# Attention: row-max fold reworked to one transpose matmul, a masked spread over four rows, and a wider score contraction

A Trainium2 kernel in raw Bass, reviewed for correctness before it was run.

## The reference

~~~python
import jax, jax.numpy as jnp
from jax import lax
import numpy as np
D_MODEL = 1024
BATCH = 1
SEQ = 2048
DEPTH = 1
GRID_W = 64
CTX_LEN = 256
HEAD_DIM = 64
N_Q_HEADS = 8
N_KV_HEADS = 2
GQA_GROUP = N_Q_HEADS // N_KV_HEADS
ATTN_W = N_Q_HEADS * HEAD_DIM
KV_W = N_KV_HEADS * HEAD_DIM
N_FOURIER_GROUPS = 4
FOURIER_GROUP_W = 128
FOURIER_W = N_FOURIER_GROUPS * FOURIER_GROUP_W
D_MIX = ATTN_W + FOURIER_W
ROPE_FREQS = HEAD_DIM // 4
ROPE_THETA = 10000.0
Q_BLOCK = 128
EPS = 1e-6
Q0 = 0
K0 = Q0 + ATTN_W
V0 = K0 + KV_W
GA0 = V0 + KV_W
F0 = GA0 + ATTN_W
GF0 = F0 + FOURIER_W
D_IN = GF0 + FOURIER_W
kernel_name = 'hybrid_fourier_gqa_dit_block'
def rmsnorm(x, g):
    xf = x.astype(jnp.float32)
    y = xf * lax.rsqrt(jnp.mean(xf * xf, axis=-1, keepdims=True) + EPS)
    return (y * g.astype(jnp.float32)).astype(x.dtype)
def modulation(cond, w_mod, b_mod):
    m = jax.nn.silu(cond) @ w_mod + b_mod
    shift, scale, gate = jnp.split(m, 3, axis=-1)
    return shift, scale, gate
def axial_rope_tables(rows):
    row = jnp.repeat(jnp.arange(rows, dtype=jnp.float32), GRID_W)
    col = jnp.tile(jnp.arange(GRID_W, dtype=jnp.float32), rows)
    inv = ROPE_THETA ** (-jnp.arange(ROPE_FREQS, dtype=jnp.float32) / ROPE_FREQS)
    ang = jnp.stack([row[:, None] * inv, col[:, None] * inv], axis=1)
    return jnp.cos(ang)[:, None], jnp.sin(ang)[:, None]
def apply_axial_rope(t, cos, sin):
    b, n, h, _ = t.shape
    tf = t.astype(jnp.float32).reshape(b, n, h, 2, 2, ROPE_FREQS)
    t1, t2 = tf[..., 0, :], tf[..., 1, :]
    out = jnp.stack([t1 * cos - t2 * sin, t2 * cos + t1 * sin], axis=-2)
    return out.reshape(b, n, h, HEAD_DIM).astype(t.dtype)
def split_heads(t, n_heads):
    return t.reshape(t.shape[0], t.shape[1], n_heads, HEAD_DIM)
def blocked_gqa(q, k, v):
    b, n = q.shape[:2]
    nb = n // Q_BLOCK
    qb = (q * HEAD_DIM ** -0.5).reshape(b, nb, Q_BLOCK, N_KV_HEADS, GQA_GROUP, HEAD_DIM)
    qb = jnp.moveaxis(qb, 1, 0)
    def one_block(qblk):
        s = jnp.einsum('bqkgd,bskd->bkgqs', qblk, k, preferred_element_type=jnp.float32)
        p = jax.nn.softmax(s.astype(jnp.float32), axis=-1).astype(v.dtype)
        return jnp.einsum('bkgqs,bskd->bqkgd', p, v)
    ob = lax.map(one_block, qb)
    return jnp.moveaxis(ob, 0, 1).reshape(b, n, ATTN_W)
def fourier_mix(u, w_f):
    b, n, _ = u.shape
    ug = u.reshape(b, n, N_FOURIER_GROUPS, FOURIER_GROUP_W).astype(jnp.float32)
    z = jnp.fft.fft2(ug, axes=(1, 3), norm='ortho').real.astype(u.dtype)
    y = jnp.einsum('bngc,gcd->bngd', z, w_f)
    return y.reshape(b, n, FOURIER_W)
def gated_merge(p, attn_out, w_f, w_o):
    ga = p[..., GA0:F0]
    fu = p[..., F0:GF0]
    gf = p[..., GF0:D_IN]
    y = jnp.concatenate([attn_out * jax.nn.silu(ga), fourier_mix(fu, w_f) * jax.nn.silu(gf)], axis=-1)
    return y @ w_o
def setup_inputs(seed: int = 0) -> dict:
    key = jax.random.key(seed)
    ks = jax.random.split(key, 13)
    f32 = jnp.float32
    x = jax.random.normal(ks[0], (BATCH, SEQ, D_MODEL), f32)
    c = jax.random.normal(ks[1], (BATCH, D_MODEL), f32)
    ctx = jax.random.normal(ks[2], (BATCH, CTX_LEN, D_MODEL), f32)
    c_ctx = 0.5 * jax.random.normal(ks[3], (D_MODEL,), f32)
    norm_g = 1.0 + 0.02 * jax.random.normal(ks[4], (DEPTH, D_MODEL), f32)
    w_mod = 0.5 * D_MODEL ** -0.5 * jax.random.normal(ks[5], (DEPTH, D_MODEL, 3 * D_MODEL), f32)
    b_mod = 0.01 * jax.random.normal(ks[6], (DEPTH, 3 * D_MODEL), f32)
    w_in = D_MODEL ** -0.5 * jax.random.normal(ks[7], (DEPTH, D_MODEL, D_IN), f32)
    q_g = 1.0 + 0.02 * jax.random.normal(ks[8], (DEPTH, HEAD_DIM), f32)
    k_g = 1.0 + 0.02 * jax.random.normal(ks[9], (DEPTH, HEAD_DIM), f32)
    w_f = FOURIER_GROUP_W ** -0.5 * jax.random.normal(ks[10], (DEPTH, N_FOURIER_GROUPS, FOURIER_GROUP_W, FOURIER_GROUP_W), f32)
    w_o = D_MIX ** -0.5 * jax.random.normal(ks[11], (DEPTH, D_MIX, D_MODEL), f32)
    final_g = 1.0 + 0.02 * jax.random.normal(ks[12], (D_MODEL,), f32)
    return {'x': x, 'c': c, 'ctx': ctx, 'c_ctx': c_ctx, 'norm_g': norm_g, 'w_mod': w_mod, 'b_mod': b_mod,
            'w_in': w_in, 'q_g': q_g, 'k_g': k_g, 'w_f': w_f, 'w_o': w_o, 'final_g': final_g}
def reference(x, c, ctx, c_ctx, norm_g, w_mod, b_mod, w_in, q_g, k_g, w_f, w_o, final_g):
    rows = x.shape[1] // GRID_W
    cos, sin = axial_rope_tables(rows)
    for l in range(DEPTH):
        shift, scale, gate = modulation(c, w_mod[l], b_mod[l])
        shift_c, scale_c, gate_c = modulation(c_ctx, w_mod[l], b_mod[l])
        h = rmsnorm(x, norm_g[l]) * (1 + scale[:, None]) + shift[:, None]
        hc = rmsnorm(ctx, norm_g[l]) * (1 + scale_c) + shift_c
        update_ctx = l + 1 < DEPTH
        if update_ctx:
            pc = hc @ w_in[l]
            pc_kv = pc[..., K0:GA0]
        else:
            pc_kv = hc @ w_in[l][:, K0:GA0]
        k_ctx = rmsnorm(split_heads(pc_kv[..., :KV_W], N_KV_HEADS), k_g[l])
        v_ctx = split_heads(pc_kv[..., KV_W:], N_KV_HEADS)
        p = h @ w_in[l]
        q = apply_axial_rope(rmsnorm(split_heads(p[..., Q0:K0], N_Q_HEADS), q_g[l]), cos, sin)
        k = apply_axial_rope(rmsnorm(split_heads(p[..., K0:V0], N_KV_HEADS), k_g[l]), cos, sin)
        v = split_heads(p[..., V0:GA0], N_KV_HEADS)
        attn = blocked_gqa(q, jnp.concatenate([k, k_ctx], axis=1), jnp.concatenate([v, v_ctx], axis=1))
        x_new = x + gate[:, None] * gated_merge(p, attn, w_f[l], w_o[l])
        if update_ctx:
            qc = rmsnorm(split_heads(pc[..., Q0:K0], N_Q_HEADS), q_g[l])
            attn_c = blocked_gqa(qc, k_ctx, v_ctx)
            ctx = ctx + gate_c * gated_merge(pc, attn_c, w_f[l], w_o[l])
        x = x_new
    return rmsnorm(x, final_g)
_drawn_inputs = setup_inputs
def setup_inputs(seed=0):
    import zlib
    import numpy as np
    out = dict(_drawn_inputs(seed))
    spreads = {}
    factors = {'ctx': 8.0,
     'c_ctx': 8.0,
     'norm_g': 8.0,
     'b_mod': 8.0,
     'q_g': 8.0,
     'k_g': 8.0,
     'final_g': 2.89}
    for name, (base, spread) in spreads.items():
        noise = np.random.default_rng([zlib.crc32(name.encode()), seed]).standard_normal(out[name].shape)
        drawn = base * np.exp(spread * noise) if base else spread * noise
        out[name] = __import__('jax').numpy.asarray(drawn.astype(out[name].dtype))
    for name, factor in factors.items():
        out[name] = (out[name] * factor).astype(out[name].dtype)
    return out
~~~

## The kernel before

This version passed the check below.

Parts that the change does not touch are left out, as marked.

~~~python
import concourse.bass as bass
from concourse import mybir
from contextlib import ExitStack
F32 = mybir.dt.float32
F32R = mybir.dt.float32r
ALU = mybir.AluOpType
ACT = mybir.ActivationFunctionType
X_AXIS = mybir.AxisListType.X
P = 128
D = 1024
KD = D // P
SEQ = 2048
CTX = 256
TT = SEQ // P
KEYS = SEQ + CTX
KT = KEYS // P
HD = 64
HQ = 8
HKV = 2
HN = HQ + HKV
ATTN_W = HQ * HD
KV_W = HKV * HD
QKV_W = ATTN_W + 2 * KV_W
GA0 = QKV_W
F0 = GA0 + ATTN_W
FOUR_W = 512
GF0 = F0 + FOUR_W
GROUPS = 4
REST_W = ATTN_W + 2 * FOUR_W
MT = REST_W // P
QB = 512
NQB = SEQ // QB
NB = HQ * NQB
EPS = 1e-6
RADIX = 4
SUB = SEQ // RADIX
SUBT = SUB // P
CH = 2 * P
NCH = REST_W // CH
M_ORDER = (4, 5, 6, 7, 0, 1, 2, 3, 8, 9, 10, 11)
C_ORDER = tuple(m // 2 for m in M_ORDER[::2])
# ... lines 42 to 55 left out
def x_norm(nc, dve, k, s, slot):
    dve.wait_ge(k.s_sum, s + 1)
    nc.vector.tensor_scalar(k.stat_eps[slot][:], k.stat[slot][:], 1.0 / D, EPS, ALU.mult, ALU.add).then_inc(k.s_eps, 1)
    dve.wait_ge(k.s_rstd, s + 1)
    for e in range(2):
# ... lines 61 to 63 left out
def project_qkv(nc, k, d):
    with ExitStack() as ctx:
        def sb(name, shape, dt=F32):
            return ctx.enter_context(nc.sbuf_tensor(name, shape, dt))
        def ps(name, shape):
            return ctx.enter_context(nc.psum_tensor(name, shape, F32))
        W = 2 * P
        VECS = 5 * KD
# ... lines 72 to 104 left out
        S = k.sem
# ... lines 106 to 132 left out
        PAIR_N = TT // 2
# ... lines 134 to 195 left out
        def _(pool):
            def head_gain(t, slot, is_ctx=False):
# ... lines 198 to 202 left out
                nc.gpsimd.tensor_tensor(qk_g[:, h0:h1, :].rearrange("p h d -> p (h d)"),
                                        qkv[slot][:, h0 * HD:h1 * HD], k.head_bc[:, h0 * HD:h1 * HD],
                                        ALU.mult).then_inc(s_g, 1)
                pool.wait_ge(s_hmean, t + 1)
                nc.gpsimd.tensor_tensor(hrstd[:, h0:h1], hstat[:, h0:h1], k.minus_half[:, h0:h1],
# ... lines 208 to 232 left out
        def _(act):
# ... lines 234 to 264 left out
            def double_heads(t, is_ctx=False):
                h0, h1 = heads(is_ctx)
                act.wait_ge(s_r, t + 1)
                nc.scalar.activation(qk_rot[:, h0:h1, 1, :], qk_rot[:, h0:h1, 0, :], ACT.Copy).then_inc(s_dup, 1)
            def qk_hi(t, slot, key0, uses=None):
                act.wait_ge(s_tr, t + 1)
                if uses is not None:
# ... lines 272 to 274 left out
                nc.scalar.activation(k.k_hi2[:, :, bass.ds(key0, P)], tr_ps[2][:, 0:HKV, :],
                                     ACT.Copy).then_inc(s_trhi, 1)
            act.dma_start(k.ident[:], d["ident"]).then_inc(s_ident, 16)
            for i, rows in enumerate((d["c"][0], d["c_ctx"], d["b_mod"][0, 0:2 * D], d["norm_g"][0])):
                lo = (0, 1, 2, 4)[i] * KD
                act.dma_start(vec_rows[lo:lo + rows.shape[0] // P, :],
                              rows.rearrange("(k p) -> k p", p=P)).then_inc(s_vec_in, 16)
            act.wait_ge(s_vec, 1)
            act.wait_ge(s_pad, 1)
# ... lines 284 to 320 left out
        def _(dve):
            dve.sem_inc(s_hst[0], 32)
            dve.sem_inc(s_hst[1], 32)
            def h_split(s, slot, uses=None, s_prev_tiles=None):
                dve.wait_ge(s_h, s * 4 + 6)
                if uses is not None:
# ... lines 327 to 331 left out
                nc.vector.tensor_tensor(h_lo[slot][:], h[:], h_hi[slot][:].bitcast(F32), ALU.subtract).then_inc(s_hsplit, 1)
            def head_norm(t, slot, key_tile, rope=None):
                is_ctx = rope is None
                h0, h1 = heads(is_ctx)
# ... lines 336 to 341 left out
                if not is_ctx or t:
                    dve.wait_ge(s_hrstd, t)
                nc.vector.reduce_sum(hstat[:, h0:h1], qk_sq[:, h0:h1, :], X_AXIS).then_inc(s_hsum, 1)
                dve.wait_ge(s_vhi, t + 1)
                nc.vector.tensor_tensor(v_hl[:, :, HD:P], v, v_hl[:, :, 0:HD].bitcast(F32), ALU.subtract).then_inc(s_v, 1)
                dve.wait_ge(s_hsum, t + 1)
                nc.vector.tensor_scalar(hstat[:, h0:h1], hstat[:, h0:h1], 1.0 / HD, EPS, ALU.mult,
                                        ALU.add).then_inc(s_hmean, 1)
                dve.wait_ge(s_g, t + 1)
                dve.wait_ge(s_hrstd, t + 1)
                if is_ctx:
# ... lines 353 to 355 left out
                    nc.vector.tensor_tensor(qk_rot[:, h0:h1, 0, :], qk_g[:, h0:h1, :],
                                            hrstd[:, h0:h1].unsqueeze(2).broadcast_to([P, n, HD]),
                                            ALU.mult).then_inc(s_n, 1)
                    dve.wait_ge(s_n, t + 1)
                    dve.sem_inc(s_r, 1)
                    return
                nc.vector.tensor_tensor(qk_n[:], qk_g[:], hrstd[:].unsqueeze(2).broadcast_to([P, HN, HD]),
                                        ALU.mult).then_inc(s_n, 1)
                tslot, e, loads = rope
                dve.wait_ge(s_table[tslot], loads * 32)
                dve.wait_ge(s_n, t + 1)
                nc.vector.tensor_tensor(qk_sin[:], qk_n[:], sin_t[tslot][:, e:e + 1, :].broadcast_to([P, HN, HD]), ALU.mult)
                nc.vector.tensor_tensor(qk_n[:], qk_n[:], cos_t[tslot][:, e:e + 1, :].broadcast_to([P, HN, HD]),
                                        ALU.mult).then_inc(s_c, 1)
                dve.wait_ge(s_c, t + 1)
                dve.wait_ge(s_tr, t)
                def half(buf, n_half):
                    return buf.rearrange("p h (a f) -> p h a f", a=2)[:, :, :, n_half * HD // 4:(n_half + 1) * HD // 4]
                rot = qk_rot[:, :, 0, :]
                nc.vector.tensor_tensor(half(rot, 0), half(qk_n[:], 0), half(qk_sin[:], 1), ALU.subtract)
                nc.vector.tensor_tensor(half(rot, 1), half(qk_n[:], 1), half(qk_sin[:], 0), ALU.add).then_inc(s_r, 1)
            def qk_lo(t, slot, key0, is_ctx=False):
                dve.wait_ge(s_trhi, t + 1)
                if not is_ctx:
                    for g in range(2):
                        lo = q_hilo[slot][HD:P, 4 * g:4 * g + 4, :]
                        nc.vector.tensor_tensor(lo, tr_ps[g][HD:P], lo.bitcast(F32), ALU.subtract)
                nc.vector.tensor_tensor(k.k_lo1[0:HD, :, bass.ds(key0, P)], tr_ps[2][0:HD, 0:HKV, :],
                                        k.k_hi2[0:HD, :, bass.ds(key0, P)].bitcast(F32), ALU.subtract).then_inc(s_trlo, 1)
            nc.vector.memset(cond_pad[:], 0.0).then_inc(s_pad, 1)
            nc.vector.memset(k.zero_one[:, 0:HD].bitcast(F32), 0.0)
            nc.vector.memset(k.zero_one[:, HD:P].bitcast(F32), 1.0)
            nc.vector.memset(k.k_lo1[HD:HD + 1, :, :].bitcast(F32), 1.0)
            dve.wait_ge(s_cond, 1)
            nc.vector.tensor_copy(vec_cols[:], vec_ps).then_inc(s_vecsb, 1)
            x_norm(nc, dve, k, 0, 0)
            x_norm(nc, dve, k, 1, 1)
            dve.wait_ge(s_vecsb, 1)
            dve.wait_ge(s_cols, 1)
            for g, out in enumerate((k.shift, k.scale)):
                bias = vec_cols[:, (2 + g) * KD:(3 + g) * KD].rearrange("p (h f) -> p h f", h=2)
                for side in range(2):
                    cols = col_ps[:, :, 2 * g * 32:2 * (g + 1) * 32].rearrange("p f (h r) -> p h f r", h=2)
                    last = nc.vector.tensor_tensor(out[:, side, :].rearrange("p (h f) -> p h f", h=2),
                                                   cols[:, :, :, side], bias, ALU.add)
            last.then_inc(s_scale, 1)
            dve.wait_ge(s_scale, 1)
            for side in range(2):
                last = nc.vector.scalar_tensor_tensor(k.scale[:, side, :], k.scale[:, side, :], 1.0,
                                                      vec_cols[:, 4 * KD:5 * KD], ALU.add, ALU.mult)
            last.then_inc(s_gated, 1)
            dve.wait_ge(s_whi, 1)
# ... lines 408 to 414 left out
            nc.vector.tensor_scalar(k.head_bc[:, 0:ATTN_W].rearrange("p (h d) -> p h d", d=HD),
                                    gain_rows[:, 0:1, :].broadcast_to([P, HQ, HD]), HD ** -0.5, None, ALU.mult)
            nc.vector.tensor_copy(k.head_bc[:, ATTN_W:HN * HD].rearrange("p (h d) -> p h d", d=HD),
                                  gain_rows[:, 1:2, :].broadcast_to([P, HKV, HD])).then_inc(s_hrow, 1)
            h_split(1, 1, 1)
            x_norm(nc, dve, k, 2, 0)
            head_norm(0, 0, TT)
            def window(s, par, m):
                if isinstance(s, int) and s == 1:
                    head_norm(1, 1, TT + 1)
                    qk_lo(0, 0, SEQ, True)
                else:
                    head_norm(s * 2 - 1, 1, s * 2 - 3, (1 - par, 1, m))
# ... lines 428 to 434 left out
                if isinstance(s, int) and s == 1:
                    qk_lo(1, 1, SEQ + P, True)
                else:
                    qk_lo(s * 2 - 1, 1, (s - 2) * (2 * P) + P)
            run(dve, window)
        @block.tensor
        def _(pe):
# ... lines 442 to 477 left out
            pe.sem_inc(s_qp, 2)
            pe.wait_ge(s_ident, 16)
            pe.wait_ge(s_vec_in, 16 * 4)
            nc.tensor.transpose(vec_ps, vec_rows[:], k.ident[0:VECS, 0:VECS]).then_inc(s_vec, 1)
            pe.wait_ge(s_cond, 1)
            for c in range(KD):
                pe.wait_ge(s_mod[c], 16)
                for i in range(4):
                    last = nc.tensor.matmul(row_ps[32 * i:32 * (i + 1), :], cond_pad[:, c, :],
                                            w_mod[c][:, i * 512:(i + 1) * 512], start=(c == 0), stop=(c == KD - 1))
                if c == KD // 2:
# ... lines 489 to 491 left out
            for f in range(4):
                last = nc.tensor.transpose(col_ps[:, f, :], mod_row[:, f * P:(f + 1) * P], k.ident[:])
            last.then_inc(s_cols, 1)
            x_transpose(0, 0, range(2, 4))
# ... lines 496 to 507 left out
                head_transpose(s * 2 - 2, is_ctx)
                if exists(s + 1):
                    x_transpose(s + 1, 1 - par, (2, 3))
                if exists(s):
                    project_kv(s, s * 2, par, 0)
                    project_q(s, s * 2 + 1, par, 1)
                head_transpose(s * 2 - 1, is_ctx)
                if exists(s):
                    project_kv(s, s * 2 + 1, par, 1)
            run(pe, window)
MAX_CHUNKS = [512, 512, 512, 512, 256]
MAX_USES = QB // P * len(MAX_CHUNKS)
MAX_AT = (3, 4, 3, 4, 3, 3, 0, 0, 0)
LO_AFTER = (1, 0, 1, 0, 1, 0, 0, 0, 0)
MAX_ROW_AT = 6
PAIRS = KT // 2
POOL_LO = (0, 2, 4, 6)
def attention(nc, k, d):
    with ExitStack() as ctx:
        def sb(name, shape, dt=F32):
            return ctx.enter_context(nc.sbuf_tensor(name, shape, dt))
        def ps(name, shape):
            return ctx.enter_context(nc.psum_tensor(name, shape, F32))
        q_hilo = [sb(f"blk_q_hilo{i}", [P, QB], F32R) for i in range(2)]
        q_negm = [sb(f"blk_q_negm{i}", [P, QB], F32R) for i in range(2)]
        chunk_max = sb("chunk_max", [P, QB // P, len(MAX_CHUNKS)])
        neg_max = sb("neg_max", [P, QB // P], F32R)
        ident_r = sb("ident_r", [P, P], F32R)
        prob_at = nc.sbuf_base
        prob = [sb(f"prob{i}", [P, 2 * QB]) for i in range(3)]
        prob_hi = [sb(f"prob_hi{i}", [P, 2 * QB], F32R) for i in range(3)]
        prob_lo = [nc.alloc_sbuf_tensor_at(f"prob_lo{i}", [P, 2 * QB], F32R, offset=prob_at + 8 * QB * i)
                   for i in range(3)]
        v_one = sb("v_one", [P, KT, HKV, P], F32R)
        part = sb("part", [HD, QB])
        hi_sum = sb("hi_sum", [P, QB])
        lo_sum = [sb(f"lo_sum{i}", [HD + 1, QB]) for i in range(2)]
        att = [sb(f"att{i}", [HD, QB]) for i in range(2)]
        max_ps = [ps(f"max_ps{i}", [P, QB]) for i in range(2)]
        s_ps = [ps(f"s_ps{i}", [P, 2 * QB]) for i in range(2)]
        hi_ps = ps("hi_ps", [P, QB])
        lo_ps = ps("lo_ps", [P, QB])
        S = k.sem
        s_q = [S("blk_q_loaded0"), S("blk_q_loaded1")]
        s_mfull, s_mfree = S("max_bank_full"), S("max_bank_free")
        s_vone = S("v_one_ready")
        s_neg, s_ident = S("neg_max_done"), S("ident_rounded")
        s_score, s_exp = S("scores_ready"), S("scores_exponentiated")
        s_lo_dve, s_lo_pool = S("prob_lo_dve"), S("prob_lo_pool")
        s_pv, s_hisum, s_losum = S("pv_done"), S("hi_sum_copied"), S("lo_sum_copied")
        s_part, s_add, s_att = S("v_lo_part_moved"), S("first_att_sum"), S("att_ready")
        s_st = [S("att_stored0"), S("att_stored1")]
        att_v, den_v, q_v = k.att_dram, k.den_dram, k.q_dram
        HALF = NB // HKV
        N_IT = HALF // 2
        def run(engine, body):
            for kvh in range(HKV):
                with engine.Fori(0, N_IT - 1) as i:
                    body(i * 2 + HALF * kvh, 0, kvh, kvh)
                    body(i * 2 + (HALF * kvh + 1), 1, kvh, kvh)
                body(HALF * kvh + HALF - 2, 0, kvh, kvh)
                body(HALF * kvh + HALF - 1, 1, kvh, kvh + 1 if kvh + 1 < HKV else None)
        def slot2(slot, j):
            return (slot * PAIRS + j) % 2
        def slot3(j):
            return j % 3
        k.s_ast, k.s_pv, k.s_hisum, k.s_losum = s_st, s_pv, s_hisum, s_losum
        block = k.block
        @block.sync
        def _(sp):
            def load(b, slot):
                sp.dma_start(q_hilo[slot][:].bitcast(F32), q_v[b]).then_inc(s_q[slot], 16)
                sp.dma_start(q_negm[slot][0:HD, :].bitcast(F32), q_v[b][0:HD, :]).then_inc(s_q[slot], 16)
            load(0, 0)
            load(1, 1)
            for c in range(2):
                sp.dma_start(k.w_raw[c], k.w_rest_v[C_ORDER[c]]).then_inc(k.s_raw[c], 16)
            sp.dma_start(k.hh0[:].bitcast(F32), k.h_v[0][0]).then_inc(k.s_hh[0], 16)
            sp.dma_start(k.hl0[:].bitcast(F32), k.h_v[0][1]).then_inc(k.s_hl[0], 16)
            def body(b, slot, kvh, next_kvh):
                sp.wait_ge(s_score, b * PAIRS + PAIRS)
                if next_kvh is not None and not (isinstance(b, int) and b + 2 >= NB):
                    load(b + 2, slot)
                sp.wait_ge(s_att, b + 2)
                sp.dma_start(att_v[b], att[slot][:]).then_inc(s_st[slot], 16)
                sp.wait_ge(s_losum, b + 2)
                sp.dma_start(den_v[b], lo_sum[slot][HD:HD + 1, :]).then_inc(s_st[slot], 16)
            run(sp, body)
            for slot in range(2):
                sp.wait_ge(s_st[slot], 32 * (NB // 2 + 1))
        @block.gpsimd
        def _(pool):
# ... lines 600 to 608 left out
            lo(0, 0)
            def body(b, slot, kvh, next_kvh):
                for j in POOL_LO[1:]:
                    lo(b, j)
                if next_kvh is not None:
                    lo(b + 1, POOL_LO[0])
                pool.wait_ge(s_hisum, b + 2)
# ... lines 616 to 623 left out
        def _(act):
# ... lines 625 to 639 left out
            exponentials(0, 0, 0)
            def body(b, slot, kvh, next_kvh):
                for j in range(1, PAIRS):
                    exponentials(b, slot, j)
                    if j == 1:
                        move_part(b)
                if next_kvh is not None:
                    exponentials(b + 1, 1 - slot, 0)
                evacuate(b, slot)
                if next_kvh is None:
                    move_part(b + 1)
            run(act, body)
        @block.vector
        def _(dve):
            dve.sem_inc(s_mfree, 2)
            nc.vector.memset(hi_sum[:], 0.0).then_inc(s_hisum, 1)
            def reduce(b, slot, u):
                qt, kc = divmod(u, len(MAX_CHUNKS))
                bank = max_ps[(slot * (MAX_USES + 1) + u) % 2]
                dve.wait_ge(s_mfull, b * (MAX_USES + 1) + (u + 1))
                last = nc.vector.reduce_max(chunk_max[:, qt, kc:kc + 1], bank[:, 0:MAX_CHUNKS[kc]], X_AXIS)
                return last.then_inc(s_mfree, 1)
            def negate(b, slot):
                dve.wait_ge(s_mfree, b * (MAX_USES + 1) + (MAX_USES + 2))
                nc.vector.tensor_reduce(neg_max[:], chunk_max[:], X_AXIS, ALU.max, negate=True).then_inc(s_neg, 1)
            def max_row(b, slot):
                bank = max_ps[(slot * (MAX_USES + 1) + MAX_USES) % 2]
                dve.wait_ge(s_mfull, b * (MAX_USES + 1) + (MAX_USES + 1))
                dve.wait_ge(s_q[slot], (b - slot) * 16 + 32)
                nc.vector.tensor_copy(q_negm[slot][HD:HD + 1, :], bank[HD:HD + 1, :]).then_inc(s_mfree, 1)
            def lo(b, slot, j):
                if j in POOL_LO:
                    return
                dve.wait_ge(s_exp, b * PAIRS + (j + 3))
                nc.vector.tensor_tensor(prob_lo[slot3(j)][:], prob[slot3(j)][:], prob_hi[slot3(j)][:].bitcast(F32),
                                        ALU.subtract).then_inc(s_lo_dve, 1)
            def evacuate(b, slot):
                dve.wait_ge(s_pv, b * PAIRS + (PAIRS + 3))
                dve.wait_ge(s_att, b + 1)
                nc.vector.tensor_copy(hi_sum[:], hi_ps[:]).then_inc(s_hisum, 1)
            def split_rest(n):
                dve.wait_ge(k.s_raw[n], 16)
                dve.wait_ge(k.s_rest_hi[n], 16)
                nc.vector.tensor_tensor(k.w_rest_lo[n][:], k.w_raw[n], k.w_rest_hi[n][:].bitcast(F32),
                                        ALU.subtract).then_inc(k.s_wlo, 1)
            nc.vector.memset(v_one[:, :, :, HD:P].bitcast(F32), 1.0)
            nc.vector.tensor_copy(v_one[:, :, :, 0:HD], k.v_hl[:, :, :, 0:HD].bitcast(F32)).then_inc(s_vone, 1)
            nc.vector.tensor_copy(ident_r[:], k.ident[:]).then_inc(s_ident, 1)
            for u in range(MAX_USES):
                reduce(0, 0, u)
            negate(0, 0)
            max_row(0, 0)
            def body(b, slot, kvh, next_kvh):
                u = 0
                for j in range(PAIRS):
                    n_max = MAX_AT[j] if next_kvh is not None else 0
                    for n in range(max(n_max, 1)):
                        if n < n_max:
                            reduce(b + 1, 1 - slot, u)
                            u += 1
                        if n == min(LO_AFTER[j], max(n_max, 1) - 1) and j + 1 < PAIRS:
                            lo(b, slot, j + 1)
                    if n_max and u == MAX_USES:
                        negate(b + 1, 1 - slot)
                    if next_kvh is not None and j == MAX_ROW_AT:
                        max_row(b + 1, 1 - slot)
                    if next_kvh is None and j in (3, 5):
                        split_rest((j - 3) // 2)
                evacuate(b, slot)
            run(dve, body)
        @block.tensor
        def _(pe):
            pe.sem_inc(s_pv, 3)
            def max_use(b, slot, kvh, u):
                qt, kc = divmod(u, len(MAX_CHUNKS))
                bank = max_ps[(slot * (MAX_USES + 1) + u) % 2]
                if u == 0:
                    pe.wait_ge(s_q[slot], (b - slot) * 16 + 32)
                pe.wait_ge(s_mfree, b * (MAX_USES + 1) + (u + 1))
                key0 = sum(MAX_CHUNKS[:kc])
                nc.tensor.matmul(bank[:, 0:MAX_CHUNKS[kc]], q_hilo[slot][:, qt * P:(qt + 1) * P],
                                 k.k_hi2[:, kvh, key0:key0 + MAX_CHUNKS[kc]], start=True, stop=True).then_inc(s_mfull, 1)
            def broadcast_max(b, slot):
                pe.wait_ge(s_neg, b + 1)
                pe.wait_ge(s_mfree, b * (MAX_USES + 1) + (MAX_USES + 1))
                bank = max_ps[(slot * (MAX_USES + 1) + MAX_USES) % 2]
                for qt in range(QB // P):
                    last = nc.tensor.matmul(bank[:, qt * P:(qt + 1) * P], neg_max[:, qt:qt + 1].broadcast_to([P, P]),
                                            ident_r[:], start=True, stop=True)
                last.then_inc(s_mfull, 1)
            def scores(b, slot, kvh, j, e):
                if j == 0 and e == 0:
                    pe.wait_ge(s_mfree, (b + 1) * (MAX_USES + 1) + 2)
                if e == 0:
                    pe.wait_ge(s_exp, b * PAIRS + (j + 1))
                keys = slice((2 * j + e) * P, (2 * j + e + 1) * P)
                out = s_ps[slot2(slot, j)][:, e * QB:(e + 1) * QB]
                nc.tensor.matmul(out, k.k_hi2[:, kvh, keys], q_hilo[slot][:], start=True, stop=False)
                last = nc.tensor.matmul(out, k.k_lo1[0:HD + 1, kvh, keys], q_negm[slot][0:HD + 1, :],
                                        start=False, stop=True)
                if e == 1:
                    last.then_inc(s_score, 1)
            def pv(b, slot, kvh, j, e):
                if j == 0 and e == 0:
                    pe.wait_ge(s_hisum, b + 1)
                    pe.wait_ge(s_losum, b + 1)
                if e == 0:
                    pe.wait_ge(s_exp, b * PAIRS + (j + 3))
                    if j in POOL_LO:
                        pe.wait_ge(s_lo_pool, b * len(POOL_LO) + (POOL_LO.index(j) + 1))
                    else:
                        before = sum(1 for m in range(j) if m not in POOL_LO)
                        pe.wait_ge(s_lo_dve, b * (PAIRS - len(POOL_LO)) + (before + 1))
                kt = 2 * j + e
                q = slice(e * QB, (e + 1) * QB)
                hi, lo = prob_hi[slot3(j)][:, q], prob_lo[slot3(j)][:, q]
                first, final = kt == 0, kt == KT - 1
                nc.tensor.matmul(hi_ps[:], k.v_hl[:, kt, kvh, :], hi, start=first, stop=final)
                nc.tensor.matmul(lo_ps[:], k.zero_one[:], hi, start=first, stop=False)
                last = nc.tensor.matmul(lo_ps[:], v_one[:, kt, kvh, :], lo, start=False, stop=final)
                if e == 1:
                    last.then_inc(s_pv, 1)
            for u in range(MAX_USES):
                max_use(0, 0, 0, u)
            pe.wait_ge(s_vone, 1)
            pe.wait_ge(s_ident, 1)
            broadcast_max(0, 0)
            for j in range(2):
                for e in range(2):
                    scores(0, 0, 0, j, e)
            def body(b, slot, kvh, next_kvh):
                u = 0
                for j in range(PAIRS):
                    n_max = MAX_AT[j] if next_kvh is not None else 0
                    if j + 2 < PAIRS:
                        ahead = [(scores, b, slot, kvh, j + 2, e) for e in range(2)]
                    elif next_kvh is not None:
                        ahead = [(scores, b + 1, 1 - slot, next_kvh, j + 2 - PAIRS, e) for e in range(2)]
                    else:
                        ahead = []
                    here = [(pv, b, slot, kvh, j, e) for e in range(2)]
                    for n, (f, *args) in enumerate(ahead + here):
                        if n == 2 and next_kvh is not None and j == MAX_ROW_AT:
                            broadcast_max(b + 1, 1 - slot)
                        f(*args)
# ... lines 785 to 789 left out
AT_U_EVEN = TAIL0
AT_W_HI = (204768, 196576, TAIL0 + 16384, TAIL0 + 24576, TAIL0 + 32768, TAIL0 + 40960)
AT_W_LO = (147232, 155424, TAIL0 + 49152, TAIL0 + 57344, TAIL0 + 65536, TAIL0 + 73728)
AT_HH = (180192, TAIL0 + 81920)
AT_HL = (163808, TAIL0 + 98304)
AT_STAGE = TAIL0 + 114688
AT_DEN = AT_STAGE + 4096
AT_SMALL = AT_DEN + 512
AT_U_ODD = 212960
MINUS_MB, PLUS_MB, PLUS_MA = 0, 1, 2
CLASSES = (1, 3, 0, 2)
CLASS_SOURCE = (2, 2, 0, 1)
ATT_LOADS = 5
def load_attention(sp, k, g, att, inv, gate, sem):
# ... lines 804 to 808 left out
    for e in range(2):
        rows = slice(e * HD, (e + 1) * HD)
        sp.dma_start(att[rows], att_v[blk][e][:, :, cols]).then_inc(sem, 16)
        sp.dma_start(inv[rows], inv_v[blk][e][:, cols].partition_broadcast(HD)).then_inc(sem, 16)
    sp.dma_start(gate, k.rest_dram[0:ATTN_W // P, :, blk * QB + slot * half:blk * QB + (slot + 1) * half]
                 .rearrange("m p t -> p m t")).then_inc(sem, 16)
def tail(nc, k, d):
    with ExitStack() as ctx:
        def at(name, offset, shape, dt=F32):
            return nc.alloc_sbuf_tensor_at(name, shape, dt, offset=offset)
        TG = QB
        N_TG = SEQ // TG
        NG = MT - GROUPS
        LAST = (N_TG - 1) * MT
# ... lines 823 to 840 left out
        SPLIT_ORDER = (2, 3, 0, 1)
# ... lines 842 to 844 left out
        AT_M = AT_W_LO[2]
# ... lines 846 to 851 left out
        AT_ZS, AT_ZD, AT_ZO = AT_W_LO[4], AT_W_HI[4], AT_HH[1]
# ... lines 853 to 860 left out
        OG = 2 * P
        N_OG = SEQ // OG
        AF = ATTN_W // P
        ATT, FOU = slice(0, AF), slice(AF, KD)
# ... lines 865 to 867 left out
        AT_OUT = AT_W_HI[2]
# ... lines 869 to 882 left out
        acc = [ctx.enter_context(nc.psum_tensor(f"acc{i}", [P, TG], F32)) for i in range(GROUPS)]
        o_ps = [ctx.enter_context(nc.psum_tensor(f"o_ps{i}", [P, 2, 512], F32)) for i in range(2)]
        z_ps = [o_ps[i // 2][:, i % 2, :] for i in range(4)]
        S = k.sem
# ... lines 887 to 918 left out
        ATT_DONE = NB * PAIRS + 3
        PRE_STEPS, G_STEPS = 2, 10
        FOLD_STEPS = GROUPS * (PRE_STEPS + G_STEPS)
        Z_TILES = 4 * SUBT
        block = k.block
        @block.sync
        def _(sp):
# ... lines 926 to 935 left out
            sp.wait_ge(s_wlo, NCH)
            sp.dma_start(chan[:], d["chan"]).then_inc(s_in, 16)
            sp.dma_start(wf[:], d["w_f"][0].rearrange("g c n -> c g n")).then_inc(s_in, 16)
            for tg in range(N_TG):
# ... lines 940 to 1097 left out
        def _(dve):
# ... lines 1099 to 1106 left out
            for c in range(KD):
# ... lines 1108 to 1110 left out
                nc.vector.scalar_tensor_tensor(k.gate_bc[:], k.final_bc[:], k.cond_act[:, c:c + 1], k.gate_bc[:],
                                               ALU.mult, ALU.add).then_inc(s_gacc, 1)
            dve.wait_ge(s_acc, LAST)
            for g in range(GROUPS):
# ... lines 1115 to 1159 left out
            def gate_w_o(c):
                dve.wait_ge(s_w[c // 4], 16)
                raw = w_o_raw[c // 4][:, c % 4, :]
                nc.vector.tensor_tensor(raw, raw, k.gate_bc[:], ALU.mult).then_inc(s_wg, 1)
            for n in range(3 * SUBT):
                z_low(n)
# ... lines 1166 to 1170 left out
            def att_gate(g):
                slot = g % 2
                dve.wait_ge(s_att_in[slot], 16 * ATT_LOADS * (g // 2 + 1))
                nc.vector.tensor_tensor(yin[slot][:, ATT, :], yin[slot][:, ATT, :], inv[slot][:],
                                        ALU.mult).then_inc(s_norm, 1)
                dve.wait_ge(s_norm, g + 1)
                return nc.vector.tensor_tensor(yin[slot][:, ATT, :], yin[slot][:, ATT, :], gin[slot][:, ATT, :], ALU.mult)
# ... lines 1178 to 1203 left out
            for g in range(N_OG):
# ... lines 1205 to 1211 left out
                for e in range(2):
# ... lines 1213 to 1219 left out
                    dve.wait_ge(s_sum, t + 1)
                    nc.vector.tensor_scalar(mean[e][:], stat[e][:], 1.0 / D, EPS, ALU.mult, ALU.add).then_inc(s_mean, 1)
                    dve.wait_ge(s_rstd, t + 1)
                    nc.vector.scalar_tensor_tensor(res[e][:], res[e][:], rstd[e][:], k.final_bc[:], ALU.mult,
                                                   ALU.mult).then_inc(s_out, 1)
        @block.tensor
        def _(pe):
            for tg in range(N_TG):
# ... lines 1228 to 1230 left out
                for n in range(MT):
# ... lines 1232 to 1238 left out
                    if tg == 1 and n == MT - 1:
# ... lines 1240 to 1248 left out
                        for i in range(2):
                            nc.tensor.matmul(z_ps[i], chan[:, i, :], wf[:].rearrange("p g c -> p (g c)"), start=True,
                                             stop=True).then_inc(s_m, 1)
            pe.wait_ge(s_mlo, 3)
            def m_rows(g, part):
# ... lines 1254 to 1289 left out
            def dft(step, cls, part, kt, g):
                cols = slice(part * P, (part + 1) * P)
                return split_matmul(nc.tensor, acc[g][:], z_hi[cls][:, kt, g, cols], z_lo[cls][:, kt, g, cols],
                                    tab[cls][:, kt, 0, :], tab[cls][:, kt, 1, :], kt == 0, kt == SUBT - 1)
            def dft_columns(step, cls, part, z0=None):
                pe.wait_ge(s_tab[cls], 16)
                for g in range(GROUPS):
# ... lines 1297 to 1341 left out
def build(nc, d):
    with ExitStack() as ctx:
        def sb(name, shape, dt=F32):
            return ctx.enter_context(nc.sbuf_tensor(name, shape, dt))
        def dram(name, shape):
            return nc.dram_tensor(name, shape, F32, kind="Internal").ap()
        k = Shared()
        k.sem = lambda name: ctx.enter_context(nc.semaphore(name))
# ... lines 1350 to 1359 left out
        with ExitStack() as inner:
            def sbi(name, shape, dt=F32):
                return inner.enter_context(nc.sbuf_tensor(name, shape, dt))
# ... lines 1363 to 1368 left out
            with ExitStack() as first:
                k.scale = first.enter_context(nc.sbuf_tensor("scale", [P, 2, KD], F32))
                k.shift = first.enter_context(nc.sbuf_tensor("shift", [P, 2, KD], F32))
                k.head_bc = first.enter_context(nc.sbuf_tensor("head_bc", [P, HN * HD], F32))
                k.wqkv_hi = first.enter_context(nc.sbuf_tensor("wqkv_hi", [P, KD, QKV_W], F32R))
                k.wqkv_lo = first.enter_context(nc.sbuf_tensor("wqkv_lo", [P, KD, QKV_W], F32R))
                k.x = [first.enter_context(nc.sbuf_tensor(f"x{i}", [P, 2, D], F32)) for i in range(2)]
                k.square = first.enter_context(nc.sbuf_tensor("square", [P, 2, D], mybir.dt.bfloat16))
                k.stat, k.stat_eps, k.rstd = ([first.enter_context(nc.sbuf_tensor(f"{name}{i}", [P, 2], F32))
                                               for i in range(2)] for name in ("stat", "stat_eps", "rstd"))
                k.minus_half = first.enter_context(nc.sbuf_tensor("minus_half", [P, HN], F32))
# ... lines 1380 to 1401 left out
def constants():
    import numpy as np
    grid_w, theta, freqs = 64, 10000.0, HD // 4
    pos = np.arange(SEQ)
    inv = np.float32(theta) ** (-np.arange(freqs, dtype=np.float32) / np.float32(freqs))
    ang = np.stack([(pos // grid_w).astype(np.float32)[:, None] * inv,
                    (pos % grid_w).astype(np.float32)[:, None] * inv], axis=1)
    ang = np.repeat(ang[:, :, None, :], 2, axis=2).reshape(SEQ, HD)
    c = np.arange(P)
    chan_ang = 2 * np.pi * np.outer(c, c) / P
    norm = 1.0 / np.sqrt(float(SEQ) * P)
    chan = np.stack([np.cos(chan_ang), np.sin(chan_ang)], axis=1) * norm
    p, m = np.arange(SUB)[:, None], np.arange(SUB)[None, :]
    half = SUB // 2
    turn = 2 * np.pi / SEQ
    dft = np.stack([np.where(p <= half, np.cos(turn * (4 * m * p % SEQ)), -np.sin(turn * (4 * m * p % SEQ))),
                    np.where(p < half, np.cos(turn * ((4 * m + 2) * p % SEQ)), -np.sin(turn * ((4 * m + 2) * p % SEQ))),
                    np.cos(turn * ((4 * m + 1) * p % SEQ))]).astype(np.float32)
    bits = dft.view(np.uint32)
    hi = (((bits + np.uint32(0x7FF) + ((bits >> np.uint32(12)) & np.uint32(1))) >> np.uint32(12)) << np.uint32(12))
    hi = hi.view(np.float32)
    dft = np.stack([hi, dft - hi], axis=2).reshape(3, SUBT, P, 2, SUB).transpose(0, 2, 1, 3, 4)
    return {"ident": np.eye(P, dtype=np.float32), "cos": np.cos(ang).astype(np.float32),
            "sin": np.sin(ang).astype(np.float32), "chan": chan.astype(np.float32),
            "dft": np.ascontiguousarray(dft)}
_INS = ["x", "c", "ctx", "c_ctx", "norm_g", "w_mod", "b_mod", "w_in", "q_g", "k_g", "w_f", "w_o", "final_g"]
def kernel(**inputs):
    import numpy as np
    import concourse.bacc as bacc
    from concourse.bass_utils import run_bass_kernel_spmd as launch
    nc = bacc.Bacc("TRN2", target_bir_lowering=False, num_devices=1)
    arrays = {name: np.ascontiguousarray(inputs[name]) for name in _INS}
    arrays.update(constants())
    d = {}
    feeds = {}
    for name, a in arrays.items():
        feeds[f"in_{name}"] = a
        d[name] = nc.dram_tensor(f"in_{name}", a.shape, mybir.dt.from_np(a.dtype), kind="ExternalInput").ap()
    d["out"] = nc.dram_tensor("out_x", (1, SEQ, D), F32, kind="ExternalOutput").ap()
# ... lines 1441 to 1444 left out
~~~

## The change

The negated row maxima of a query block used to be spread over all partitions by four float32r matmuls, and one row of the result was copied beside the queries. Now the four columns of maxima sit at columns 64 to 67 of a zeroed `neg_max`, and a single matmul against the identity puts them on PSUM partitions 64 to 67. One VectorE multiply with a block-diagonal 0/1 mask lays them into four rows of `q_negm`. Four rows of ones in `k_lo1` make the score matmul add the right maximum for every query tile, so three matmuls per block are saved.

~~~diff
--- before.py
+++ after.py
@@ -384,9 +384,9 @@
                                         k.k_hi2[0:HD, :, bass.ds(key0, P)].bitcast(F32), ALU.subtract).then_inc(s_trlo, 1)
             nc.vector.memset(cond_pad[:], 0.0).then_inc(s_pad, 1)
             nc.vector.memset(k.zero_one[:, 0:HD].bitcast(F32), 0.0)
             nc.vector.memset(k.zero_one[:, HD:P].bitcast(F32), 1.0)
-            nc.vector.memset(k.k_lo1[HD:HD + 1, :, :].bitcast(F32), 1.0)
+            nc.vector.memset(k.k_lo1[HD:HD + QB // P, :, :].bitcast(F32), 1.0)
             dve.wait_ge(s_cond, 1)
             nc.vector.tensor_copy(vec_cols[:], vec_ps).then_inc(s_vecsb, 1)
             x_norm(nc, dve, k, 0, 0)
             x_norm(nc, dve, k, 1, 1)
@@ -519,8 +519,9 @@
 MAX_USES = QB // P * len(MAX_CHUNKS)
 MAX_AT = (3, 4, 3, 4, 3, 3, 0, 0, 0)
 LO_AFTER = (1, 0, 1, 0, 1, 0, 0, 0, 0)
 MAX_ROW_AT = 6
+MAX_ROWS = HD + QB // P
 PAIRS = KT // 2
 POOL_LO = (0, 2, 4, 6)
 def attention(nc, k, d):
     with ExitStack() as ctx:
@@ -530,9 +531,10 @@
             return ctx.enter_context(nc.psum_tensor(name, shape, F32))
         q_hilo = [sb(f"blk_q_hilo{i}", [P, QB], F32R) for i in range(2)]
         q_negm = [sb(f"blk_q_negm{i}", [P, QB], F32R) for i in range(2)]
         chunk_max = sb("chunk_max", [P, QB // P, len(MAX_CHUNKS)])
-        neg_max = sb("neg_max", [P, QB // P], F32R)
+        neg_max = sb("neg_max", [P, MAX_ROWS], F32R)
+        tile_mask = sb("tile_mask", [MAX_ROWS, QB // P, P])
         ident_r = sb("ident_r", [P, P], F32R)
         prob_at = nc.sbuf_base
         prob = [sb(f"prob{i}", [P, 2 * QB]) for i in range(3)]
         prob_hi = [sb(f"prob_hi{i}", [P, 2 * QB], F32R) for i in range(3)]
@@ -550,9 +552,9 @@
         S = k.sem
         s_q = [S("blk_q_loaded0"), S("blk_q_loaded1")]
         s_mfull, s_mfree = S("max_bank_full"), S("max_bank_free")
         s_vone = S("v_one_ready")
-        s_neg, s_ident = S("neg_max_done"), S("ident_rounded")
+        s_neg, s_ident, s_mask = S("neg_max_done"), S("ident_rounded"), S("tile_mask_loaded")
         s_score, s_exp = S("scores_ready"), S("scores_exponentiated")
         s_lo_dve, s_lo_pool = S("prob_lo_dve"), S("prob_lo_pool")
         s_pv, s_hisum, s_losum = S("pv_done"), S("hi_sum_copied"), S("lo_sum_copied")
         s_part, s_add, s_att = S("v_lo_part_moved"), S("first_att_sum"), S("att_ready")
@@ -579,8 +581,9 @@
                 sp.dma_start(q_hilo[slot][:].bitcast(F32), q_v[b]).then_inc(s_q[slot], 16)
                 sp.dma_start(q_negm[slot][0:HD, :].bitcast(F32), q_v[b][0:HD, :]).then_inc(s_q[slot], 16)
             load(0, 0)
             load(1, 1)
+            sp.dma_start(tile_mask[HD:MAX_ROWS], d["tile_mask"]).then_inc(s_mask, 16)
             for c in range(2):
                 sp.dma_start(k.w_raw[c], k.w_rest_v[C_ORDER[c]]).then_inc(k.s_raw[c], 16)
             sp.dma_start(k.hh0[:].bitcast(F32), k.h_v[0][0]).then_inc(k.s_hh[0], 16)
             sp.dma_start(k.hl0[:].bitcast(F32), k.h_v[0][1]).then_inc(k.s_hl[0], 16)
@@ -660,14 +663,16 @@
                 last = nc.vector.reduce_max(chunk_max[:, qt, kc:kc + 1], bank[:, 0:MAX_CHUNKS[kc]], X_AXIS)
                 return last.then_inc(s_mfree, 1)
             def negate(b, slot):
                 dve.wait_ge(s_mfree, b * (MAX_USES + 1) + (MAX_USES + 2))
-                nc.vector.tensor_reduce(neg_max[:], chunk_max[:], X_AXIS, ALU.max, negate=True).then_inc(s_neg, 1)
+                nc.vector.tensor_reduce(neg_max[:, HD:MAX_ROWS], chunk_max[:], X_AXIS, ALU.max, negate=True).then_inc(s_neg, 1)
             def max_row(b, slot):
                 bank = max_ps[(slot * (MAX_USES + 1) + MAX_USES) % 2]
                 dve.wait_ge(s_mfull, b * (MAX_USES + 1) + (MAX_USES + 1))
                 dve.wait_ge(s_q[slot], (b - slot) * 16 + 32)
-                nc.vector.tensor_copy(q_negm[slot][HD:HD + 1, :], bank[HD:HD + 1, :]).then_inc(s_mfree, 1)
+                rows = bank[HD:MAX_ROWS, 0:P].unsqueeze(1).broadcast_to([QB // P, QB // P, P])
+                nc.vector.tensor_tensor(q_negm[slot][HD:MAX_ROWS, :].rearrange("p (a q) -> p a q", q=P), rows,
+                                        tile_mask[HD:MAX_ROWS], ALU.mult).then_inc(s_mfree, 1)
             def lo(b, slot, j):
                 if j in POOL_LO:
                     return
                 dve.wait_ge(s_exp, b * PAIRS + (j + 3))
@@ -681,8 +686,10 @@
                 dve.wait_ge(k.s_raw[n], 16)
                 dve.wait_ge(k.s_rest_hi[n], 16)
                 nc.vector.tensor_tensor(k.w_rest_lo[n][:], k.w_raw[n], k.w_rest_hi[n][:].bitcast(F32),
                                         ALU.subtract).then_inc(k.s_wlo, 1)
+            nc.vector.memset(neg_max[:].bitcast(F32), 0.0)
+            dve.wait_ge(s_mask, 16)
             nc.vector.memset(v_one[:, :, :, HD:P].bitcast(F32), 1.0)
             nc.vector.tensor_copy(v_one[:, :, :, 0:HD], k.v_hl[:, :, :, 0:HD].bitcast(F32)).then_inc(s_vone, 1)
             nc.vector.tensor_copy(ident_r[:], k.ident[:]).then_inc(s_ident, 1)
             for u in range(MAX_USES):
@@ -722,21 +729,18 @@
             def broadcast_max(b, slot):
                 pe.wait_ge(s_neg, b + 1)
                 pe.wait_ge(s_mfree, b * (MAX_USES + 1) + (MAX_USES + 1))
                 bank = max_ps[(slot * (MAX_USES + 1) + MAX_USES) % 2]
-                for qt in range(QB // P):
-                    last = nc.tensor.matmul(bank[:, qt * P:(qt + 1) * P], neg_max[:, qt:qt + 1].broadcast_to([P, P]),
-                                            ident_r[:], start=True, stop=True)
-                last.then_inc(s_mfull, 1)
+                nc.tensor.matmul(bank[0:MAX_ROWS, 0:P], neg_max[:], ident_r[:], start=True, stop=True).then_inc(s_mfull, 1)
             def scores(b, slot, kvh, j, e):
                 if j == 0 and e == 0:
                     pe.wait_ge(s_mfree, (b + 1) * (MAX_USES + 1) + 2)
                 if e == 0:
                     pe.wait_ge(s_exp, b * PAIRS + (j + 1))
                 keys = slice((2 * j + e) * P, (2 * j + e + 1) * P)
                 out = s_ps[slot2(slot, j)][:, e * QB:(e + 1) * QB]
                 nc.tensor.matmul(out, k.k_hi2[:, kvh, keys], q_hilo[slot][:], start=True, stop=False)
-                last = nc.tensor.matmul(out, k.k_lo1[0:HD + 1, kvh, keys], q_negm[slot][0:HD + 1, :],
+                last = nc.tensor.matmul(out, k.k_lo1[0:MAX_ROWS, kvh, keys], q_negm[slot][0:MAX_ROWS, :],
                                         start=False, stop=True)
                 if e == 1:
                     last.then_inc(s_score, 1)
             def pv(b, slot, kvh, j, e):
@@ -1420,10 +1424,11 @@
     bits = dft.view(np.uint32)
     hi = (((bits + np.uint32(0x7FF) + ((bits >> np.uint32(12)) & np.uint32(1))) >> np.uint32(12)) << np.uint32(12))
     hi = hi.view(np.float32)
     dft = np.stack([hi, dft - hi], axis=2).reshape(3, SUBT, P, 2, SUB).transpose(0, 2, 1, 3, 4)
+    mask = np.repeat(np.eye(QB // P, dtype=np.float32)[:, :, None], P, axis=2)
     return {"ident": np.eye(P, dtype=np.float32), "cos": np.cos(ang).astype(np.float32),
-            "sin": np.sin(ang).astype(np.float32), "chan": chan.astype(np.float32),
+            "sin": np.sin(ang).astype(np.float32), "chan": chan.astype(np.float32), "tile_mask": mask,
             "dft": np.ascontiguousarray(dft)}
 _INS = ["x", "c", "ctx", "c_ctx", "norm_g", "w_mod", "b_mod", "w_in", "q_g", "k_g", "w_f", "w_o", "final_g"]
 def kernel(**inputs):
     import numpy as np
~~~

## The check

The check is the build for the chip, then a run in the instruction-level simulator with its race detector on. The run must end, and the outputs must be finite and agree with the reference within bounds. The ways it can end:

A. it passes
B. a data race: two accesses to the same memory (SBUF, PSUM or DRAM) that nothing orders, a PSUM bank conflict among them
C. a semaphore race: a wait that different increments can meet, or an increment or clear that is not ordered with a wait and can change what the wait sees
D. deadlock or hang: instructions wait on each other for ever, whether the build finds the cycle, the simulator stops, or the run times out
E. NaN or inf turns up in an output or on the way
F. wrong values: finite, but they differ from the reference by more than the check allows
G. a read of memory that was never written or still holds another tile's data, or an access out of bounds
H. the build refuses the kernel: no space, an operand or instruction that the hardware rules do not allow, or a check of the builder such as low-precision accumulation
I. the chip stops the program with an error

## The review, before the run

**Algebra.** `mask[r, a, :]` is 1 only for r == a. So `q_negm[64+r, a*128+q]` is tile r's maximum where a == r and 0 elsewhere. Rows 64..67 of `k_lo1` are ones, so the sum over four rows is the old single row. Multiplying a float32r value by 1.0 changes nothing. Safe.

**Shapes and operand rules.**
- `neg_max[:]` is [128, 68] and `ident_r` is [128, 128]. The output `bank[0:MAX_ROWS, 0:P]` is [68, 128], inside one bank.
- The multiply has one PSUM input and one SBUF input, and everything starts at partition 64.
- The mask DMA moves (4, 4, 128) into `tile_mask[HD:MAX_ROWS]`. The shapes match and only those rows are read.
- `k_lo1`'s allocation is not shown. The old `[0:HD + 1]` slices suggest it is taller than 65 rows. Small risk.

**Uninitialised reads.** The matmul reads all 68 columns of `neg_max`. `memset(neg_max[:].bitcast(F32), 0.0)` covers columns 0..63, and `negate` covers the rest.

**Memset against negate against PE.** The memset has no increment of its own. `negate` waits `s_mfree` >= 22 (2 initial plus 20 reduces), the reduces all later on the same engine. PE waits `s_neg`. Ordered.

**Semaphores.** A block still has 21 `s_mfull` and 21 `s_mfree` increments: 20 chunk uses and one max row. Score waits of `(b + 1) * 21 + 2` still fit. `s_mask` gets 16 once, is waited for once, and SP issues the load without needing DVE. No cycle.

**Reuse of `q_negm` and the max bank.** The load waits for `s_score`, `max_row` waits for that load, and the next bank use waits `s_mfree`. Unchanged.

**PSUM bits.** M = 68 touches three quadrants, but every later use of the bank has `start=True`. Safe.

**SBUF layout: the place that deserves the least trust.** Attention tensors are stack allocated, while prefetch buffers sit at fixed addresses through `AT_W_LO = (147232, 155424, ...)`, `AT_HL`, `AT_HH`, `AT_W_HI` and `AT_U_ODD = 212960`. Nothing shown after the attention allocations checks the stack top.

The change adds 2048 bytes for `tile_mask` and 256 for `neg_max`, so everything after them moves up by 2304 bytes.

- Attention before the change: 8192 for q buffers, 128 for the padded small ones, 512 identity, 24576 `prob` and `prob_hi`, 18432 `v_one`, 12288 for `part`, `hi_sum`, `lo_sum`, `att`. Total 64128.
- Below it: `k_hi2`, `k_lo1` and `v_hl` at 18432 each, `zero_one` 512, and probably `ident`, `gate_bc` and `final_bc` at 8704. Total about 64512.
- The Trainium skill's SBUF page gives 224 KiB per partition with 16 KiB of DMA descriptor scratch. `AT_U_ODD` plus a 16 KiB buffer reaches 229344, almost the very top, so the scratch plausibly lies at the bottom.

The old end is then at least 145024, leaving at most 2208 bytes below 147232. The new end is at least 147328. The tail of `att[1]` would lie on the start of `w_rest_lo[0]`. If the scratch is instead on top and `w_raw` fills the gap, the slack is the same.

`split_rest(0)` writes `w_rest_lo[0]` on DVE during the last block. Meanwhile SP may still be reading `att[1]` from two blocks earlier for its store. The waits shown on DVE include `s_att` but not `s_st`. GpSimd later writes `att[1]` again, and the tail's PE reads those bytes as weights. Nothing shown orders these pairs, because they were never meant to share memory. The first symptom would be a race report, with corrupted weights behind it. `prob_lo` moves with `prob_at`, so that alias survives.

The estimate rests on allocations that are not shown. With about 16 KiB more room, everything else passes.

Chances: A 37%, B 47%, C 1%, D 1%, E 1%, F 6%, G 3%, H 4%, I 0%.

Forecast: B.

## The result

The version failed with a data race.

~~~text
RaceCondition: Single-core race (core 0)
WRITE(w_rest_lo0_2486) without proper synchronization with prior op READ(att1) that updates att_stored1 to 496, but this WRITE only waited on att_stored1 >= 480. The prior op is SDMA packets on HWDGE queue of SP (qSPDynamicHW) engines 0,1,2,3,4,5,6,7,8,9,10,11,12,13,14,15 (#197 on engine 0).
Prior Instruction I-2634 :  SP DMACopy out=[dt.float32@att_scratch_set:R[SP_tmp_2632][[512, 64], [1, 512]], R64[SP_bcreg1_lo:SP_bcreg1_hi]] in=[dt.float32@att1_set:[[512, 64], [1, 512]], R64[SP_bcreg1_lo:SP_bcreg1_hi]] queue=qSPDynamicHW mode=Copy oob_is_err=True cce_op=AluOpType.bypass single_packet=False ant_dge_precooked=False  update:S[att_stored1]+=16
Current Instruction I-4078 : DVE TensorTensor wait:S[w_rest_hi_loaded0]>=16 out=[dt.float32r@w_rest_lo0_2486_set:[[2048, 128], [1, 2048]]] in=[dt.float32@u_odd_2483_set:[[4096, 128], [1, 2048]], dt.float32@w_rest_hi0_2484_set:[[2048, 128], [1, 2048]]] op=AluOpType.subtract  update:S[w_rest_lo_ready]++1
~~~

## The repair

A later version passed the same check. Against the failing version:

~~~diff
--- before.py
+++ after.py
@@ -527,26 +527,26 @@
     with ExitStack() as ctx:
         def sb(name, shape, dt=F32):
             return ctx.enter_context(nc.sbuf_tensor(name, shape, dt))
         def ps(name, shape):
             return ctx.enter_context(nc.psum_tensor(name, shape, F32))
         q_hilo = [sb(f"blk_q_hilo{i}", [P, QB], F32R) for i in range(2)]
         q_negm = [sb(f"blk_q_negm{i}", [P, QB], F32R) for i in range(2)]
         chunk_max = sb("chunk_max", [P, QB // P, len(MAX_CHUNKS)])
         neg_max = sb("neg_max", [P, MAX_ROWS], F32R)
-        tile_mask = sb("tile_mask", [MAX_ROWS, QB // P, P])
         ident_r = sb("ident_r", [P, P], F32R)
         prob_at = nc.sbuf_base
         prob = [sb(f"prob{i}", [P, 2 * QB]) for i in range(3)]
         prob_hi = [sb(f"prob_hi{i}", [P, 2 * QB], F32R) for i in range(3)]
         prob_lo = [nc.alloc_sbuf_tensor_at(f"prob_lo{i}", [P, 2 * QB], F32R, offset=prob_at + 8 * QB * i)
                    for i in range(3)]
         v_one = sb("v_one", [P, KT, HKV, P], F32R)
+        tile_mask = nc.alloc_sbuf_tensor_at("tile_mask", [MAX_ROWS, QB // P, P], F32, offset=nc.sbuf_base)
         part = sb("part", [HD, QB])
         hi_sum = sb("hi_sum", [P, QB])
         lo_sum = [sb(f"lo_sum{i}", [HD + 1, QB]) for i in range(2)]
         att = [sb(f"att{i}", [HD, QB]) for i in range(2)]
         max_ps = [ps(f"max_ps{i}", [P, QB]) for i in range(2)]
         s_ps = [ps(f"s_ps{i}", [P, 2 * QB]) for i in range(2)]
         hi_ps = ps("hi_ps", [P, QB])
         lo_ps = ps("lo_ps", [P, QB])
         S = k.sem
~~~

## Which parts matter

Each of these was run through the same check:

- only the part of the repair at lines 544 to 544 (from `part = sb("part", [HD, QB])`) of the failing version: failed with a data race, as before

## Why

**The fault.** It lies in SBUF addresses, not in the new arithmetic. The attention tensors are stacked one after another by `sb(...)`. The weight prefetch buffers sit at fixed addresses, among them `AT_W_LO = (147232, 155424, ...)`. The entries 147232 and 155424 are 8192 bytes apart, and the tool shows `w_rest_lo0` as 2048 float32r per partition, which is 8192 bytes. So `w_rest_lo0` very probably starts at 147232, although the allocating line is left out.

The change adds `tile_mask = sb("tile_mask", [MAX_ROWS, QB // P, P])`, which is 4 x 128 x 4 = 2048 bytes per partition. It also widens `neg_max` from 4 to 68 columns, 256 bytes more. Every later tensor moves up by 2304 bytes. The last one on the stack is `att[1]`, and its tail now lies inside `w_rest_lo0`.

**The message.** NB is 32, so slot 1 serves the 16 odd blocks. Each block adds 16 to `att_stored1` for the `att` store and 16 for the `den` store. The final wait is `32 * (NB // 2 + 1)` = 544, while those stores give 512. So 32 must be added in lines left out, taken here as an increment before the first store.

The `att` store of slot 1's n-th block (n from 0) then brings the count to 48 + 32n. The value 496 is n = 14, block 29. The prior DMA has a register in its output address, so it is inside `Fori`. Block 29 is the last slot-1 trip of the second loop (i = 6, 6 x 2 + 17), which agrees.

The writer is `split_rest(0)`, issued at j = 3 of block 31, the one slot-1 body with `next_kvh` None. By then DVE has passed `dve.wait_ge(s_att, b + 1)` in `evacuate` of block 30, which is s_att >= 31. That means `att[1]` of block 29 has been produced. Producing it presumably required block 27's two stores, which end at 480. This would explain the 480 in the message. Nothing on DVE waits for block 29's own store, which was unnecessary while the two buffers had separate bytes.

**The repair.** It takes `tile_mask` off the stack and places it with `alloc_sbuf_tensor_at(..., offset=nc.sbuf_base)` just before `part`. `part` is [64, 512] float32, which is partitions 0 to 63 and 2048 bytes. Only rows 64 to 67 of the mask are ever written or read, also over 2048 bytes. The two share columns but no partition. The stack falls back by 2048 bytes and `att[1]` clears `w_rest_lo0`. This is a cure, since the shared bytes are gone; no wait was added.

The run of the inserted line alone still raced. The old `sb(...)` line was still there, so its 2048 bytes stayed reserved although the name was rebound. Removing that line is what moves `att[1]`; the inserted line gives the mask another home. Removal alone would leave the name undefined (not run).

**Not settled.** If X is the old stack end, the failure and the pass give 144928 < X <= 146976, assuming 147232 is right. The exact overlap, up to all of `att[1]`'s 2048 bytes, is not shown. The repaired version still carries the 256 extra bytes of `neg_max`, so less than 2048 bytes remain below 147232.

## On a chip

Yes, by the code: the two tensors really share bytes on partitions 0 to 63, so the DVE write can spoil a store still in flight, though a whole block lies between them and that pair may often come out clean. Worse, `att[1]` of block 31 appears to be written only after that block's `evacuate`, which follows `split_rest(0)` on DVE, so it would overwrite part of the low weights; its writer and the tail's readers are in lines left out. No chip run is shown.

## The review in hindsight

The review was right in letter, place and pair. The deciding step was adding up the per-partition bytes of the attention stack and setting them against 147232, with the growth worked out as 2304. It also named the right two accesses: `split_rest(0)` in the last block against the store of `att[1]` "from two blocks earlier". That is block 31 against block 29, as the tool reports. Its remark that DVE's waits include `s_att` but not `s_st` is the missing order in the message.

Its figure for the old end, at least 145024, falls inside the bracket that the failing and passing runs give. That figure rests on guesses about left-out allocations ("probably `ident`, `gate_bc` and `final_bc`") and on the descriptor scratch lying at the bottom. The sentence that the slack is the same "if the scratch is instead on top and `w_raw` fills the gap" is asserted without a sum. The review did say that the estimate depended on allocations not shown, and its 37% for a pass reflected that.

## What to carry to other kernels

When a change adds or widens a tensor on a stack allocator, add up the bytes per partition and compare the new top with every fixed address used while the stack is live. An overlap between the two kinds of allocation was not refused at build here; it appeared as a race between two tensors whose code had never needed mutual ordering. A tensor that uses only a few partitions can share columns with one that uses the others, but the old reservation must go too: the run that kept it still raced.
